# A change to a kernel

A Trainium2 kernel in Tile. Each change is traced through the code before it is run; then its result is given, and at the end why.

## The inputs

From the reference program:

~~~python
D_MODEL = 1024
BATCH = 1
SEQ = 128
DEPTH = 2
DEC_BATCH = 1
DEC_SEQ = 512
PAST_LEN = 128
GRID_W = 64
HEAD_DIM = 64
N_EVEN = (DEPTH + 1) // 2
N_ODD = DEPTH // 2
H_A = 8
Q_RANK = 256
KV_RANK = 128
NOPE_A = 64
ROPE_A = 32
V_A = 64
QK_A = NOPE_A + ROPE_A
H_B = 8
NA_ROWS = 8
NA_COLS = 16
H_C = 8
KV_C = 2
H_D = 8
KV_D = 2
SWA_HALF = 128
QBLOCK = 128
ROPE_THETA = 10000.0
EPS = 1e-6
NEG_INF = -1e30
EVEN_SPLITS = (Q_RANK, KV_RANK, ROPE_A, H_A * V_A, H_B * HEAD_DIM, H_B * HEAD_DIM, H_B * HEAD_DIM, H_B * HEAD_DIM)
EVEN_IN = sum(EVEN_SPLITS)
EVEN_MIX = H_A * V_A + H_B * HEAD_DIM
ODD_SPLITS = (H_C * HEAD_DIM, KV_C * HEAD_DIM, KV_C * HEAD_DIM, H_C * HEAD_DIM, H_D * HEAD_DIM, KV_D * HEAD_DIM, KV_D * HEAD_DIM, H_D * HEAD_DIM)
ODD_IN = sum(ODD_SPLITS)
ODD_MIX = H_C * HEAD_DIM + H_D * HEAD_DIM
kernel_name = 'hybrid_diffusion_prefix_trunk_step'
~~~

The reference program's inputs, by name, type and shape:

~~~text
x_prompt: float32 [1, 128, 1024]
x_sample: float32 [1, 512, 1024]
cache_mla_ckv: float32 [1, 1, 128, 128]
cache_mla_krope: float32 [1, 1, 128, 32]
cache_na_k: float32 [1, 1, 8, 128, 64]
cache_na_v: float32 [1, 1, 8, 128, 64]
cache_gqa_k: float32 [1, 1, 2, 128, 64]
cache_gqa_v: float32 [1, 1, 2, 128, 64]
cache_swa_k: float32 [1, 1, 2, 128, 64]
cache_swa_v: float32 [1, 1, 2, 128, 64]
c: float32 [1, 1024]
c_ctx: float32 [1024]
norm_g: float32 [2, 1024]
w_mod: float32 [2, 1024, 3072]
b_mod: float32 [2, 3072]
w_in_even: float32 [1, 1024, 2976]
mla_qa_g: float32 [1, 256]
w_q_up: float32 [1, 256, 768]
mla_kva_g: float32 [1, 128]
w_kv_up: float32 [1, 128, 1024]
mla_q_g: float32 [1, 96]
mla_k_g: float32 [1, 96]
na_q_g: float32 [1, 64]
na_k_g: float32 [1, 64]
na_rpb: float32 [1, 8, 15, 31]
w_out_even: float32 [1, 1024, 1024]
w_in_odd: float32 [1, 1024, 2560]
gqa_q_g: float32 [1, 64]
gqa_k_g: float32 [1, 64]
swa_q_g: float32 [1, 64]
swa_k_g: float32 [1, 64]
swa_sink: float32 [1, 8]
w_out_odd: float32 [1, 1024, 1024]
~~~

## The kernel

This version passes the check below. Parts that the changes do not touch are left out, as marked.

~~~python
from contextlib import ExitStack
import numpy as np
import concourse.bass as bass
import concourse.tile as tile
from concourse import mybir
from concourse._compat import with_exitstack
F32 = mybir.dt.float32
F32R = mybir.dt.float32r
AF = mybir.ActivationFunctionType
OP = mybir.AluOpType
AX = mybir.AxisListType
PSUM = bass.MemoryType.PSUM
DRAM = bass.MemoryType.DRAM
D = 1024
EPS = 1e-6
BIG = 1e30
BB = (2900, 2950, 2600, 2950)
EFILL = 3750
BUDA = 1040
CF0, CF1 = 6000, 3250
BUDC0, BUDC1 = 2000, 1900
BUDD0, BUDD = 950, 1100
NGD = 2
NW, NRAW = 9, 4
C_G, C_B, C_NAQ, C_NAK, C_MQ, C_MK, N_COLS = 0, 16, 64, 65, 66, 67, 68
R_QA, R_KVA, R_NAK, R_MQ, R_MK = 0, 256, 384, 512, 576
R_GQ, R_GK, R_SQ, R_SK, R_SINK, N_ROWS = 640, 768, 896, 1024, 1152, 1160
@with_exitstack
def trunk_kernel(ctx: ExitStack, tc: tile.TileContext, a: dict):
    nc = tc.nc
    V, S, G, T = nc.vector, nc.scalar, nc.gpsimd, nc.tensor
    dma = nc.sync.dma_start
    def pool(name, side="left", bufs=1, space=None):
        kw = dict(name=name, bufs=bufs, reuse_waits="tile")
        if space is not None:
            kw["space"] = space
        else:
            kw["side"] = side
        return tc.alloc_tile_pool(**kw)
    psum = pool("psum", space=PSUM)
    def ps_s():
        return psum.tile([128, 2, 512], F32, tag="S", name="ps_s", bufs=2)
    def ps_t():
        return psum.tile([128, 512], F32, tag="T", name="ps_t", bufs=4)
    def f32(ap):
        return ap.bitcast(F32)
    const = pool("const")
    wp = pool("wp")
    ident = const.tile([128, 128], F32, name="ident")
    cols = const.tile([128, N_COLS], F32, name="cols")
    cT = const.tile([128, 8, 2], F32, name="cT")
    sc = const.tile([128, 8, 32], F32, name="sc")
    bs1 = const.tile([128, 16], F32, name="bs1")
    modS = const.tile([128, 2, 8, 2], F32, name="modS")
    modB = const.tile([128, 2, 8, 2], F32, name="modB")
    modG = const.tile([128, 2, 8, 2], F32, name="modG")
    gcol = const.tile([128, 4], F32, name="gcol")
    S.preload_act_table_set("natural_log_exp_and_others")
    dma(out=cT, in_=a["cT"])
    dma(out=cols, in_=a["cols"])
    dma(out=ident, in_=a["ident"])
    V.memset(sc, 0.0)
    ce = const.tile([128, 8, 2], F32, name="ce")
# ... lines 64 to 74 left out
    epsc = const.tile([128, 1], F32, name="epsc")
    V.memset(epsc, EPS)
    def rstd(p, ss, n, d, nm, bias=None):
        w = p.tile([128, n], F32, tag="rw" + nm, name="rw", bufs=2)
        y = p.tile([128, n], F32, tag="ry" + nm, name="ry", bufs=2)
        t = p.tile([128, n], F32, tag="rt" + nm, name="rt", bufs=2)
        S.activation(out=y, in_=ss, func=AF.Ln, scale=1.0 / d, bias=epsc if bias is None else bias)
        if bias is None:
            V.tensor_scalar(out=w, in0=ss, scalar1=-0.5 / d, scalar2=-0.5 * EPS, op0=OP.mult, op1=OP.add)
        else:
            V.tensor_scalar(out=w, in0=ss, scalar1=1.0 / d, scalar2=bias, op0=OP.mult, op1=OP.add)
            V.tensor_scalar(out=w, in0=w, scalar1=-0.5, scalar2=None, op0=OP.mult)
        hold["act"] = S.activation(out=y, in_=y, func=AF.Exp, scale=-0.5).ins
        if n == 1:
            V.scalar_tensor_tensor(out=t, in0=y, scalar=y, in1=w, op0=OP.mult, op1=OP.mult)
        else:
            V.tensor_tensor(out=t, in0=y, in1=y, op=OP.mult)
            V.tensor_tensor(out=t, in0=t, in1=w, op=OP.mult)
        V.scalar_tensor_tensor(out=y, in0=t, scalar=1.5, in1=y, op0=OP.add, op1=OP.mult)
        return y
    def seg(src, off, n, nseg=1, stride=0):
        X = src.shape[1]
        def f(k):
            return bass.AP(tensor=src.tensor, offset=src.offset + k * 128 * X + off,
                           ap=[[X, 128], [stride, nseg], [1, n]])
        return f
    we, wo = a["w_in_even"], a["w_in_odd"]
# ... lines 102 to 114 left out
    EARLY = (range(4, 8), range(4))
    LATE = (range(4), range(4, 8))
    def wo_pieces(l):
        return [("WO%d%d" % (l, hf), k) for ks in (EARLY[l], LATE[l]) for hf in range(2) for k in ks]
    pieces = [(c, k) for c in ("BP0", "BP1", "BP2", "BP3", "E0", "GA") for k in range(8)] + wo_pieces(0)
    pieces += [(c, k) for c in ("C1", "GC", "C2", "D1", "GD") for k in range(8)] + wo_pieces(1)
    raws, W = {}, {}
    st = {"load": 0, "conv": 0}
    def load_raw():
        i = st["load"]
        if i >= len(pieces):
            return
        st["load"] += 1
        c, k = pieces[i]
        f, ns, n = chunks[c]
        if i < 8:
            t = sp.tile([128, 512], F32, tag="raw0", name="raw0", bufs=8)
        else:
            t = wp.tile([128, 512], F32, tag="raw", name="raw", bufs=NRAW)
        hold["raw"] = dma(out=t[:, 0:ns * n].rearrange("p (s n) -> p s n", s=ns), in_=f(k)).ins
        raws[i] = t
    hold = {}
    def split_w(dst_hi, dst_lo, src, i):
        S.activation(out=dst_hi, in_=src, func=AF.Copy)
        (V if i % 2 else G).tensor_tensor(out=dst_lo, in0=src, in1=f32(dst_hi), op=OP.subtract)
    def after(key, f):
        with tc.issue_after(hold[key]):
            f()
    wextra = []
    def wtile():
        if wextra:
            p, nm, left = wextra[0]
            wextra[0] = (p, nm, left - 1)
            if left == 1:
                wextra.pop(0)
            return p.tile([128, 2, 512], F32R, name="%s%d" % (nm, left))
        return wp.tile([128, 2, 512], F32R, tag="W", name="W", bufs=NW)
    def conv(odd=None):
        i = st["conv"]
        if i >= len(pieces):
            return
        st["conv"] += 1
        c, k = pieces[i]
        _, ns, n = chunks[c]
        w = ns * n
        t = wtile()
        r = raws.pop(i)
        split_w(t[:, 0, 0:w], t[:, 1, 0:w], r[:, 0:w], i if odd is None else odd)
        W[c, k] = t
        if i >= 8:
            load_raw()
    PASS = ((0, 0), (0, 1), (1, 0))
    def wmod_load(p, l, c0s, n, bufs):
        t = p.tile([128, 8, len(c0s) * n], F32, tag="wm", name="wm", bufs=bufs)
        src = a["w_mod"]
        for i, c0 in enumerate(c0s):
            hold["wm"] = dma(out=t[:, :, i * n:(i + 1) * n],
                in_=bass.AP(tensor=src.tensor, offset=src.offset + l * D * 3 * D + c0,
                            ap=[[3 * D, 128], [128 * 3 * D, 8], [1, n]])).ins
        return t
    def matvec(wm, n, out, ps):
        for r in range(2):
            for g in range(4):
                T.matmul(ps[32 * g:32 * g + 32, 0:n], lhsT=sc[:, 4 * r + g, :], rhs=wm[:, 4 * r + g, 0:n],
                         start=(r == 0), stop=(r == 1))
        S.activation(out=out, in_=ps[:, 0:n], func=AF.Copy)
    def mod_cols(p, ms, ps):
        for u in range(2):
            T.transpose(ps[:, 128 * u:128 * u + 128], ms[:, 128 * u:128 * u + 128], ident)
        mc = p.tile([128, 2, 2], F32, tag="mc", name="mc", bufs=2)
        V.tensor_reduce(out=mc, in_=ps[:, 0:256].rearrange("p (u g v) -> p u v g", u=2, g=4)[:, :, 0:2], axis=AX.X, op=OP.add)
        return mc
    def mod_T(l, j, p, ms, ps):
        mc = mod_cols(p, ms, ps)
        V.tensor_scalar(out=modS[:, l, j, :], in0=mc[:, 0], scalar1=bs1[:, 8 * l + j:8 * l + j + 1],
                        scalar2=cols[:, C_G + 8 * l + j:C_G + 8 * l + j + 1], op0=OP.add, op1=OP.mult)
        V.tensor_scalar(out=modB[:, l, j, :], in0=mc[:, 1], scalar1=cols[:, C_B + 24 * l + j:C_B + 24 * l + j + 1],
                        scalar2=None, op0=OP.add)
    def mod_G(l, i, p, ms, ps):
        mc = mod_cols(p, ms, ps)
        for u in range(2):
            j = 2 * i + u
            V.tensor_scalar(out=modG[:, l, j, :], in0=mc[:, u],
                            scalar1=cols[:, C_B + 24 * l + 16 + j:C_B + 24 * l + 17 + j], scalar2=None, op0=OP.add)
    def gate_rows(l, p, which):
        gb = p.tile([128, 1024], F32, name="gb%d" % which)
        for h in range(2):
            ps = ps_t()
            for i in range(4):
                T.transpose(ps[:, 128 * i:128 * i + 128], modG[:, l, 4 * h + i, which:which + 1].to_broadcast([128, 128]),
                            ident)
            copy_ps(gb[:, 512 * h:512 * h + 512], ps)
        return gb
    def xrow(x, t, perm):
        if t == 4:
            return a["x_prompt"]
        src = a["x_sample"]
        if perm:
            return bass.AP(tensor=src.tensor, offset=src.offset + 16 * t * D, ap=[[D, 16], [64 * D, 8], [1, D]])
        return src[128 * t:128 * t + 128, :]
    def norm_rows(p, x):
        j = p.tile([128, 1024], F32, tag="junk", name="junk", bufs=1)
        ss = p.tile([128, 1], F32, tag="nss", name="nss", bufs=2)
        S.activation(out=j, in_=x, func=AF.Square, accum_out=ss)
        r = rstd(p, ss, 1, D, "n")
        V.tensor_scalar(out=x, in0=x, scalar1=r, scalar2=None, op0=OP.mult)
    def h_evac(hT, l, j, n0, n, ps, p, v, mix=False):
        sc_, sh_ = modS[:, l, j, v:v + 1], modB[:, l, j, v:v + 1]
        hi, lo = hT[:, j, 0, n0:n0 + n], hT[:, j, 1, n0:n0 + n]
        hold["h"] = S.activation(out=hi, in_=ps, func=AF.Identity, scale=sc_, bias=sh_).ins
        t = p.tile([128, n], F32, tag="h32_%d" % n, name="h32", bufs=2)
        if mix and j % 2:
            S.activation(out=t, in_=ps, func=AF.Identity, scale=sc_, bias=sh_)
        else:
            V.tensor_scalar(out=t, in0=ps, scalar1=sc_, scalar2=sh_, op0=OP.mult, op1=OP.add)
        (V if mix and j % 2 or l == 0 and j == 7 else G).tensor_tensor(out=lo, in0=t, in1=f32(hi), op=OP.subtract)
    def tok_units(hT, t, c, c0, c1, post, last):
        box = {}
        def unit(k0):
            def f():
                if k0 == 0:
                    box["ps"] = ps_t()
                ps = box["ps"]
                for k in (k0, k0 + 1):
                    for i, (x, y) in enumerate(PASS):
                        T.matmul(ps[:, 0:c1 - c0], lhsT=hT[:, k, x, 128 * t:128 * t + 128],
                                 rhs=W[c, k][:, y, c0:c1], start=(k == 0 and i == 0), stop=(k == 7 and i == 2))
                if last:
                    conv()
                    conv()
                if k0 == 6:
                    post(t, ps)
            return f
        return [(6 * (c1 - c0) / 2.4, unit(k)) for k in (0, 2, 4, 6)]
    def gate_units(hT, c, c0, dst, p, last, bufs=2):
        box = {}
        def unit(hf, k0):
            def f():
                if hf == 0 and k0 == 0:
                    box["g"] = dst()
                if k0 == 0:
                    box["ps"] = ps_t()
                ps, g = box["ps"], box["g"]
                for k in (k0, k0 + 1):
                    for i, (x, y) in enumerate(PASS):
                        T.matmul(ps[:, 0:320], lhsT=W[c, k][:, x, c0:c0 + 128],
                                 rhs=hT[:, k, y, 320 * hf:320 * hf + 320],
                                 start=(k == 0 and i == 0), stop=(k == 7 and i == 2))
                if last and hf == 1:
                    conv()
                    conv()
                if k0 == 6:
                    gs = g[:, 320 * hf:320 * hf + 320]
                    e = p.tile([128, 320], F32, tag="ge", name="ge", bufs=bufs)
                    S.activation(out=e, in_=ps[:, 0:320], func=AF.Exp, scale=-1.0)
                    S.activation(out=e, in_=e, func=AF.Ln, bias=1.0)
                    S.activation(out=e, in_=e, func=AF.Exp, scale=-1.0)
                    V.tensor_tensor(out=gs, in0=ps[:, 0:320], in1=e, op=OP.mult)
            return f
        return [(6 * 320 / 2.4, unit(hf, k)) for hf in range(2) for k in (0, 2, 4, 6)]
    filler = []
    credit = [0.0]
    def fill(ns):
        credit[0] += ns
        while filler and credit[0] > 0:
            c, f = filler.pop(0)
            f()
            credit[0] -= c
    def drain():
        fill(1e9)
        credit[0] = 0.0
    def emit(units):
        for _, f in units:
            f()
    evn = [0]
    def copy_ps(out, in_):
        evn[0] += 1
        if evn[0] % 2:
            V.tensor_copy(out, in_)
        else:
            S.activation(out=out, in_=in_, func=AF.Copy)
    def softmax_fin(P, den, n, w):
        V.reciprocal(out=den, in_=den)
        G.tensor_tensor(out=P, in0=P, in1=den[:, :, None].to_broadcast([128, n, w]), op=OP.mult)
    def gate_mul(y, o, g, perm):
        if perm:
            V.tensor_tensor(out=y.rearrange("p (r c) -> p c r", r=8), in0=o.rearrange("p (c r) -> p c r", r=8),
                            in1=g.rearrange("p (c r) -> p c r", r=8), op=OP.mult)
        else:
            V.tensor_tensor(out=y, in0=o, in1=g, op=OP.mult)
    BANDS = ((0, 3, 0, 768), (0, 4, 3, 256), (2, 6, 8, 384), (3, 6, 12, 0))
    def band_pair(p, Q, KH, KL, Vt, nb, sink, y, g, perm, budget, mid=None, late=False, pre=None):
        Ps, PT = {}, {}
        rden = p.tile([128, 4, 128], F32, tag="rden", name="rden", bufs=1) if late else None
        for e in range(2):
            PT[e] = p.tile([128, 15, 128], F32, tag="PT", name="PT", bufs=2)
        def scores(j):
# ... lines 312 to 318 left out
            for e in range(2):
                T.matmul(s[:, e, 0:w], lhsT=Q[e][:, qs], rhs=KH[e][:, 128 * b0:128 * b1], start=True, stop=False)
            for e in range(2):
                T.matmul(s[:, e, 0:w], lhsT=Q[e][:, qs], rhs=KL[e][:, 128 * b0:128 * b1], start=False, stop=True)
            P = p.tile([128, 2, 512], F32, tag="P", name="P", bufs=3)
            m = p.tile([128, 2], F32, tag="m", name="m", bufs=4)
            den = p.tile([128, 2], F32, tag="den", name="den", bufs=4)
# ... lines 326 to 341 left out
            if sink is not None:
                es = p.tile([128, 2], F32, tag="es", name="es", bufs=4)
# ... lines 344 to 359 left out
        def transp(j):
            P, w = Ps.pop(j)
            if j == 4:
# ... lines 363 to 365 left out
                pt = p.tile([128, 256], F32, tag="PTp", name="PTp", bufs=1)
# ... lines 367 to 374 left out
        def prompt_out(pt):
            ps = ps_t()
            for e in range(2):
                T.matmul(ps[64 * e:64 * e + 64, 0:128], lhsT=Vt("p", e), rhs=pt[:, 128 * e:128 * e + 128],
                         start=True, stop=True)
            V.tensor_tensor(out=y(512, 640), in0=ps[:, 0:128], in1=g[:, 512:640], op=OP.mult)
        def norm_gate():
            ps = ps_t()
            for j in range(4):
                T.transpose(ps[:, 128 * j:128 * j + 128], rden[:, j], ident)
            V.tensor_tensor(out=g[:, 0:512], in0=ps, in1=g[:, 0:512], op=OP.mult)
        def out():
            o = ps_t()
            parts = (("c", 0, 2, 0), ("c", 11, 2, 256), (0, 1, 2, 0), (1, 2, 3, 0), (2, 6, 3, 128), (3, 10, 2, 256))
            for i, (kc, i0, nj, q0) in enumerate(parts):
                for e in range(2):
                    T.matmul(o[64 * e:64 * e + 64, q0:q0 + 128 * nj], lhsT=Vt(kc, e),
                             rhs=PT[e][:, i0:i0 + 3 * (nj - 1) + 1:3, :], start=(i == 0), stop=(i == len(parts) - 1),
                             skip_group_check=True)
            gate_mul(y(0, 512), o, g[:, 0:512], perm)
        scores(4)
# ... lines 396 to 419 left out
    class Full:
        def __init__(self, p, npair, prep, score, Vt, y, gates, g0, perm, budget, tail=None):
            self.__dict__.update(locals())
            self.P, self.PT, self.Pp = {}, {}, {}
        def gate(self, i):
            return self.gates[self.g0 + i]
        def s_step(self, h, t):
# ... lines 427 to 429 left out
            P = p.tile([128, 640], F32, tag="P", name="P", bufs=4)
            m = p.tile([128, 1], F32, tag="m", name="m", bufs=4)
            den = p.tile([128, 1], F32, tag="den", name="den", bufs=4)
# ... lines 433 to 438 left out
        def p_step(self, i):
# ... lines 440 to 443 left out
            P = p.tile([128, 2, 128], F32, tag="Pp", name="Pp", bufs=1)
            m = p.tile([128, 2], F32, tag="mp", name="mp", bufs=2)
            den = p.tile([128, 2], F32, tag="denp", name="denp", bufs=2)
# ... lines 447 to 452 left out
        def t_step(self, h, t):
            p = self.p
            if t == 0:
                self.PT[h] = p.tile([128, 5, 512], F32, tag="PT", name="PT", bufs=2)
            PT = self.PT[h]
            P = self.P[h, t]
# ... lines 459 to 467 left out
        def pt_step(self, i):
            p = self.p
            P = self.Pp.pop(i)
# ... lines 471 to 473 left out
            pt = p.tile([128, 256], F32, tag="PTp", name="PTp", bufs=1)
            copy_ps(pt, ps[:, 0:256])
            ps = ps_t()
            for e in range(2):
                T.matmul(ps[64 * e:64 * e + 64, 0:128], lhsT=self.Vt(4, 2 * i + e), rhs=pt[:, 128 * e:128 * e + 128],
                         start=True, stop=True)
            V.tensor_tensor(out=self.y[i][:, 512:640], in0=ps[:, 0:128], in1=self.gate(i)[:, 512:640], op=OP.mult)
        def out(self, i):
            o = ps_t()
            for kc in range(5):
                for e in range(2):
                    T.matmul(o[64 * e:64 * e + 64, :], lhsT=self.Vt(kc if kc < 4 else 5, 2 * i + e),
                             rhs=self.PT[2 * i + e][:, kc, :], start=(kc == 0), stop=(kc == 4))
            gate_mul(self.y[i][:, 0:512], o, self.gate(i)[:, 0:512], self.perm)
        def run(self):
# ... lines 489 to 491 left out
            LAG = 2
# ... lines 493 to 515 left out
    def hi_lo(p, hi, lo, src, gain=None):
        if gain is None:
            S.activation(out=hi, in_=src, func=AF.Copy)
            V.tensor_tensor(out=lo, in0=src, in1=f32(hi), op=OP.subtract)
        else:
            S.activation(out=hi, in_=src, func=AF.Copy, scale=gain)
            V.scalar_tensor_tensor(out=lo, in0=src, scalar=gain, in1=f32(hi), op0=OP.mult, op1=OP.subtract)
    def acopy(out, in_, gain=None):
        if gain is None:
            S.activation(out=out, in_=in_, func=AF.Copy)
        else:
            S.activation(out=out, in_=in_, func=AF.Copy, scale=gain)
    def lo_of(out, src, hi, gain=None):
        if gain is None:
            V.tensor_tensor(out=out, in0=src, in1=f32(hi), op=OP.subtract)
        else:
            V.scalar_tensor_tensor(out=out, in0=src, scalar=gain, in1=f32(hi), op0=OP.mult, op1=OP.subtract)
    def q_stack(Q, e, ps, c0, c1, gain):
        a0, a1 = 64 * e, 64 * e + 64
        b0, b1 = 64 - 64 * e, 128 - 64 * e
        gn = None if gain is None else gain[a0:a1]
        acopy(Q[a0:a1, c0:c1], ps[a0:a1], gn)
        lo_of(Q[b0:b1, c0:c1], ps[a0:a1], Q[a0:a1, c0:c1], gn)
    def k_dup(K, e, dst, src, gain=None):
        a0, a1 = 64 * e, 64 * e + 64
        gn = None if gain is None else gain[a0:a1]
        for h0 in (0, 64):
            acopy(dst(K[h0:h0 + 64]), src[a0:a1], gn)
    def transposes(ps, srcs):
        for i, s in enumerate(srcs):
            w = s.shape[1]
            T.transpose(ps[0:w, 128 * i:128 * i + 128], s, ident)
# ... lines 548 to 550 left out
    hT = hp.tile([128, 8, 2, 640], F32R, name="hT")
    yAt = y0.tile([128, 4, 640], F32, name="yAt")
    yBt = yBp.tile([128, 4, 640], F32, name="yBt")
    upraw = yAt.rearrange("p a n -> p (a n)")
    yA = [yAt[:, i, :] for i in range(4)]
    yB = [yBt[:, i, :] for i in range(4)]
    gA = []
    gB = []
    def new_gB():
        gB.append(bp.tile([128, 640], F32, tag="gB", name="gB", bufs=2))
        return gB[-1]
    def new_gA():
        gA.append(ga.tile([128, 640], F32, tag="gA", name="gA", bufs=4))
        return gA[-1]
    sp = pool("start")
    wms = {}
    def start_load(q):
        wms[q] = wmod_load(sp, 0, (1024 + 256 * q, 256 * q), 256, 3)
    xs = []
    for t in range(5):
        x = sp.tile([128, 1024], F32, name="x%d" % t)
        dma(out=x, in_=xrow(None, t, True))
        xs.append(x)
    for q in range(4):
        start_load(q)
        load_raw()
        load_raw()
    for _ in range(NRAW):
        load_raw()
    for t in range(5):
        norm_rows(sp, xs[t])
    def start_mod(q):
        ps, pc = ps_t(), ps_t()
        ms = sp.tile([128, 512], F32, tag="ms", name="ms", bufs=2)
        matvec(wms.pop(q), 512, ms, ps)
        for u in range(4):
            T.transpose(pc[:, 128 * u:128 * u + 128], ms[:, 128 * u:128 * u + 128], ident)
        mc = sp.tile([128, 4, 2], F32, tag="mc", name="mc", bufs=2)
        V.tensor_reduce(out=mc, in_=pc.rearrange("p (u g v) -> p u v g", u=4, g=4)[:, :, 0:2], axis=AX.X, op=OP.add)
        for i in range(2):
            j = 2 * q + i
            V.tensor_scalar(out=modS[:, 0, j, :], in0=mc[:, i], scalar1=bs1[:, j:j + 1],
                            scalar2=cols[:, C_G + j:C_G + j + 1], op0=OP.add, op1=OP.mult)
            V.tensor_scalar(out=modB[:, 0, j, :], in0=mc[:, 2 + i], scalar1=cols[:, C_B + j:C_B + j + 1],
                            scalar2=None, op0=OP.add)
    def start_h(j):
        pa, pb = ps_t(), ps_t()
        for t in range(4):
            T.transpose(pa[:, 128 * t:128 * t + 128], xs[t][:, 128 * j:128 * j + 128], ident)
        T.transpose(pb[:, 0:128], xs[4][:, 128 * j:128 * j + 128], ident)
        h_evac(hT, 0, j, 0, 512, pa, sp, 0)
        h_evac(hT, 0, j, 512, 128, pb[:, 0:128], sp, 1)
    acc = [ps_s(), ps_s(), ps_t()]
    accs = [acc[0][:, 0], acc[0][:, 1], acc[1][:, 0], acc[1][:, 1], acc[2]]
    def start_proj(j):
        for i, (x, y) in enumerate(PASS):
            for t in range(5):
                T.matmul(accs[t][:, 0:384], lhsT=hT[:, j, x, 128 * t:128 * t + 128], rhs=W["BP0", j][:, y, 0:384],
                         start=(j == 0 and i == 0), stop=(j == 7 and i == 2), skip_group_check=True)
    def start_proj_last():
        for t in range(5):
            for i, (x, y) in enumerate(PASS):
                T.matmul(accs[t][:, 0:384], lhsT=hT[:, 7, x, 128 * t:128 * t + 128], rhs=W["BP0", 7][:, y, 0:384],
                         start=False, stop=(i == 2), skip_group_check=True)
    for j in range(8):
        if j % 2 == 0:
            start_mod(j // 2)
        start_h(j)
        conv()
        if j > 0:
            start_proj(j - 1)
    start_proj_last()
    for _ in range(NW - 8):
        conv()
    sp.release()
    e0p = pool("e0p", side="right")
    bp = pool("bp")
    naK = bp.tile([128, 4, 128], F32, name="naK")
    naV = bp.tile([128, 512], F32, name="naV")
    maskB = bp.tile([128, 896], F32, name="maskB")
    nakrow = bp.tile([128, 128], F32, name="nakrow")
    rows = a["rows"]
    KLB = [bp.tile([128, 896], F32R, name="KLB%d" % e) for e in range(2)]
    for e in range(2):
        G.memset(f32(KLB[e])[64 - 64 * e:128 - 64 * e, :], 0.0)
    def brow(t, r0, n):
        dma(out=t, in_=bass.AP(tensor=rows.tensor, offset=rows.offset + r0, ap=[[0, 128], [1, n]]))
    dma(out=naK, in_=a["nakT"])
    dma(out=naV, in_=a["nav"])
    dma(out=maskB, in_=a["maskB"])
    brow(nakrow, R_NAK, 128)
    qk, vv = {}, {}
    def b_new(p):
        qk[p] = bp.tile([128, 5, 256], F32, tag="qk", name="qk", bufs=1)
        vv[p] = bp.tile([128, 5, 128], F32, tag="vv", name="vv", bufs=2)
    def b_cache(p):
        kn = bp.tile([128, 128], F32, tag="kn", name="kn", bufs=1)
        G.tensor_tensor(out=kn, in0=qk[p][:, 4, 128:256], in1=nakrow, op=OP.mult)
        dma(out=a["new_na_k"][2 * p:2 * p + 2].rearrange("h t d -> t h d"),
            in_=kn.rearrange("t (h d) -> t h d", h=2))
        dma(out=a["new_na_v"][2 * p:2 * p + 2].rearrange("h t d -> t h d"),
            in_=vv[p][:, 4, :].rearrange("t (h d) -> t h d", h=2))
    def b_post(p):
        def f(t, ps):
            S.activation(out=vv[p][:, t, :], in_=ps[:, 256:384], func=AF.Copy)
            q = qk[p][:, t, :]
            V.tensor_copy(q, ps[:, 0:256])
            sq = bp.tile([128, 256], F32, tag="sq", name="sq", bufs=2)
            S.activation(out=sq, in_=q, func=AF.Square)
            ss = bp.tile([128, 4], F32, tag="ss", name="ss", bufs=2)
            V.tensor_reduce(out=ss, in_=sq.rearrange("p (h d) -> p h d", h=4), axis=AX.X, op=OP.add)
            r = rstd(bp, ss, 4, 64, "b")
            qv = q.rearrange("p (h d) -> p h d", h=4)
            G.tensor_tensor(out=qv, in0=qv, in1=r[:, :, None].to_broadcast([128, 4, 64]), op=OP.mult)
            if t == 4:
                b_cache(p)
        return f
    def b_prep(p):
        gq, gk = gcol[:, 0:1], gcol[:, 1:2]
        Q, KH = [], []
        for e in range(2):
            Q.append(bp.tile([128, 640], F32R, tag="Q", name="Q", bufs=2))
            KH.append(bp.tile([128, 896], F32R, tag="KH", name="KH", bufs=2))
# ... lines 674 to 693 left out
    def b_bias(p):
        nb = []
        for e in range(2):
            r = bp.tile([128, 384], F32, tag="rpb", name="rpb", bufs=2)
            dma(out=r, in_=a["rpbT"][2 * p + e])
            t = bp.tile([128, 1152], F32, tag="nb", name="nb", bufs=2)
# ... lines 700 to 703 left out
            G.tensor_tensor(out=t[:, 896:1152], in0=maskB[:, 640:896], in1=r[:, 128:384], op=OP.subtract)
            nb.append(t)
        return nb
    erow = e0p.tile([128, 384], F32, name="erow")
    kr = e0p.tile([128, 6, 32], F32, name="kr")
    lats = {}
    def e0_post(t, ps):
        j = bp.tile([128, 256], F32, tag="sq", name="sq", bufs=2)
        ss = e0p.tile([128, 2], F32, tag="ess2", name="ess2", bufs=2)
        S.activation(out=j, in_=ps[:, 0:256], func=AF.Square, scale=1.0 / 16, accum_out=ss[:, 0:1])
        S.activation(out=j[:, 0:128], in_=ps[:, 256:384], func=AF.Square, scale=128 ** -0.5, accum_out=ss[:, 1:2])
        S.activation(out=kr[:, t, :], in_=ps[:, 384:416], func=AF.Copy)
        r = rstd(e0p, ss, 2, 1, "l")
        l = e0p.tile([128, 384], F32, tag="lat", name="lat", bufs=5)
        V.scalar_tensor_tensor(out=l[:, 0:256], in0=ps[:, 0:256], scalar=r[:, 0:1], in1=erow[:, 0:256],
                               op0=OP.mult, op1=OP.mult)
        V.scalar_tensor_tensor(out=l[:, 256:384], in0=ps[:, 256:384], scalar=r[:, 1:2], in1=erow[:, 256:384],
                               op0=OP.mult, op1=OP.mult)
        if t == 4:
            dma(out=a["new_mla_ckv"], in_=l[:, 256:384])
            dma(out=a["new_mla_krope"], in_=kr[:, 4, :])
        lats[t] = l
    with tc.issue_after(hold["raw"]):
        brow(erow, R_QA, 384)
        dma(out=kr[:, 5, :], in_=a["krope_c"])
        dma(out=upraw[:, 0:1024], in_=a["w_kv_up"])
        for k in range(2):
            dma(out=upraw[:, 1024 + 768 * k:1792 + 768 * k], in_=a["w_q_up"][128 * k:128 * k + 128, :])
    b_new(0)
    sq0 = bp.tile([128, 5, 256], F32, tag="PT", name="sq0", bufs=2)
    ss0 = bp.tile([128, 20], F32, name="ss0")
# ... lines 735 to 739 left out
    r0 = rstd(bp, ss0, 20, 64, "b0")
    hold0 = hold["act"]
    for z, t0, n in groups:
        holdn = V.tensor_tensor(out=qk[0][:, t0:t0 + n].rearrange("p t (h d) -> p t h d", d=64),
                        in0=z[:, :, 0:256].rearrange("p t (h d) -> p t h d", d=64),
                        in1=r0[:, 4 * t0:4 * (t0 + n)].rearrange("p (t h) -> p t h", h=4)[:, :, :, None].to_broadcast([128, n, 4, 64]),
                        op=OP.mult).ins
    for z, t0, n in groups:
        S.activation(out=vv[0][:, t0:t0 + n], in_=z[:, :, 256:384], func=AF.Copy)
    b_cache(0)
    for p in range(4):
        if p == 0:
            u = gate_units(hT, "BP%d" % p, 384, new_gB, bp, True)
            with tc.issue_after(holdn):
                emit(u[:-4])
            with tc.issue_after(hold0), tc.issue_after(holdn):
                emit(u[-4:])
        nb = b_bias(p)
        prep = b_prep(p)
        if p > 0:
            emit(gate_units(hT, "BP%d" % p, 384, new_gB, bp, True))
        if p < 3:
            b_new(p + 1)
# ... lines 763 to 767 left out
        def Vt(kc, e, p=p):
            if kc == "c":
                return naV[:, 128 * p + 64 * e:128 * p + 64 * e + 64]
            return vv[p][:, 4 if kc == "p" else kc, 64 * e:64 * e + 64]
        band_pair(bp, *prep, Vt, nb, None, lambda c0, c1, p=p: yB[p][:, c0:c1], gB[p], True, BB[p])
        drain()
    bp.release()
    ga = pool("ga")
    at = pool("at")
    Aq = at.tile([128, 5, 8, 96], F32, name="Aq")
    Ak = at.tile([128, 6, 8, 96], F32, name="Ak")
    Av = at.tile([128, 6, 8, 64], F32, name="Av")
    ep = pool("ep")
    wq = ep.tile([128, 2, 2, 768], F32R, name="wq")
    wkv = ep.tile([128, 2, 1024], F32R, name="wkv")
    ropeE = ep.tile([128, 2, 5, 32], F32, name="ropeE")
    tabs = ep.tile([128, 4, 5, 32], F32, name="tabs")
    krow = ep.tile([128, 128], F32, name="krow")
    ckT = ep.tile([128, 128], F32, name="ckT")
    ck2 = ep.tile([128, 2, 128], F32R, name="ck2")
    dma(out=ropeE, in_=a["ropeE"])
    brow(krow, R_MQ, 128)
    dma(out=ckT, in_=a["ckvT"])
    for i in range(4):
        base, r0 = ropeE[:, i % 2], (i // 2) * 64 + (i % 2) * 32
        G.tensor_tensor(out=tabs[:, i], in0=base, in1=krow[:, None, r0:r0 + 32].to_broadcast([128, 5, 32]), op=OP.mult)
    split_w(wkv[:, 0, :], wkv[:, 1, :], upraw[:, 0:1024], 0)
    for k in range(2):
        split_w(wq[:, k, 0, :], wq[:, k, 1, :], upraw[:, 1024 + 768 * k:1792 + 768 * k], 1)
    hi_lo(ep, ck2[:, 0, :], ck2[:, 1, :], ckT)
    krs = ep.tile([128, 6], F32, name="krs")
    def e_rope_k(t):
        j = ep.tile([128, 32], F32, tag="kj", name="kj", bufs=2)
        S.activation(out=j, in_=kr[:, t, :], func=AF.Square, accum_out=krs[:, t:t + 1])
        V.tensor_scalar(out=krs[:, t:t + 1], in0=krs[:, t:t + 1], scalar1=1.0 / 96, scalar2=EPS, op0=OP.mult, op1=OP.add)
        rot = ep.tile([128, 32], F32, tag="rot", name="rot", bufs=2)
        tt = min(t, 4)
        V.tensor_tensor(out=rot, in0=kr[:, t, :], in1=tabs[:, 2, tt, :], op=OP.mult)
        if t < 4:
            m2 = ep.tile([128, 32], F32, tag="m2", name="m2", bufs=2)
            V.tensor_tensor(out=m2[:, 0:16], in0=kr[:, t, 16:32], in1=tabs[:, 3, tt, 0:16], op=OP.mult)
            V.tensor_tensor(out=m2[:, 16:32], in0=kr[:, t, 0:16], in1=tabs[:, 3, tt, 16:32], op=OP.mult)
            V.tensor_tensor(out=rot, in0=rot, in1=m2, op=OP.add)
        return rot
    def e_kv(t, lhs):
        ps = ps_s()
        for u in range(2):
            for i, (x, y) in enumerate(PASS):
                hold["mm"] = T.matmul(ps[:, u, :], lhsT=lhs(x), rhs=wkv[:, y, 512 * u:512 * u + 512], start=(i == 0),
                                      stop=(i == 2)).ins
        rot = e_rope_k(t)
        pv = ps.rearrange("p u (h x) -> p (u h) x", x=128)
        V.tensor_copy(Ak[:, t, :, 0:64], pv[:, :, 0:64])
        S.activation(out=Av[:, t], in_=pv[:, :, 64:128], func=AF.Copy)
        sq = ep.tile([128, 8, 96], F32, tag="esq", name="esq", bufs=1)
        S.activation(out=sq[:, :, 0:64], in_=pv[:, :, 0:64], func=AF.Square)
        ss = ep.tile([128, 8], F32, tag="ess", name="ess", bufs=2)
# ... lines 825 to 830 left out
    def e_q(t, LT):
# ... lines 832 to 839 left out
        sq = ep.tile([128, 8, 96], F32, tag="esq", name="esq", bufs=1)
# ... lines 841 to 843 left out
        ss = ep.tile([128, 8], F32, tag="ess", name="ess", bufs=2)
# ... lines 845 to 852 left out
        m1 = ep.tile([128, 8, 32], F32, tag="qm1", name="qm1", bufs=1)
        m2 = ep.tile([128, 8, 32], F32, tag="qm2", name="qm2", bufs=1)
# ... lines 855 to 859 left out
    def e_up(t):
        l = lats.pop(t)
        ps = ps_t()
        transposes(ps, [l[:, 128 * i:128 * i + 128] for i in range(3)])
        LT = ep.tile([128, 2, 384], F32R, tag="LT", name="LT", bufs=1)
        hi_lo(ep, LT[:, 0, :], LT[:, 1, :], ps[:, 0:384])
        e_q(t, LT)
        e_kv(t, lambda x: LT[:, x, 256:384])
# ... lines 868 to 874 left out
    tail = gate_units(hT, "GA", 384, new_gA, ep, False, 1)
    after("mm", lambda: emit(tail))
    after("act", lambda: [conv() for _ in range(8)])
    ep.release()
    e0p.release()
    hp.release()
    ap = pool("ap")
    partd = pool("partd", space=DRAM)
    parts = [partd.tile([640, 1024], F32, name="part%d" % l) for l in range(2)]
    def split_y(p, yt, src, t, i):
        r = S.activation(out=yt[:, :, 0, :], in_=src[:, :, 128 * t:128 * t + 128], func=AF.Copy).ins
        (V if i % 2 else G).tensor_tensor(out=yt[:, :, 1, :], in0=src[:, :, 128 * t:128 * t + 128],
                                          in1=f32(yt[:, :, 0, :]), op=OP.subtract)
        return r
    def part_units(l, src, p):
        out = []
        for t in range(5):
            for hf in range(2):
                box = {}
                def unit(u, t=t, hf=hf, box=box):
                    def f():
                        if u == 0:
                            if hf == 0:
                                yts[t] = p.tile([128, 4, 2, 128], F32R, tag="ytp", name="ytp", bufs=2)
                                split_y(p, yts[t], src, t, t)
                            box["ps"] = ps_t()
                        ps = box["ps"]
                        for i in (2 * u, 2 * u + 1):
                            k = EARLY[l][i]
                            for j, (x, y) in enumerate(PASS):
                                T.matmul(ps, lhsT=yts[t][:, i, x, :], rhs=W["WO%d%d" % (l, hf), k][:, y, :],
                                         start=(i == 0 and j == 0), stop=(i == 3 and j == 2))
                            if t == 4:
                                conv()
                        if u == 1:
                            c = p.tile([128, 512], F32, tag="part", name="part", bufs=2)
                            copy_ps(c, ps)
                            dma(out=parts[l][128 * t:128 * t + 128, 512 * hf:512 * hf + 512], in_=c)
# ... lines 913 to 916 left out
    def mod_units(p, l, what):
        out = []
        for i in range(4 if what == "gate" else 8):
            box = {}
            def ld(i=i, box=box):
                if what == "gate":
                    box["wm"] = wmod_load(p, l, (2048 + 256 * i,), 256, 2)
                else:
                    box["wm"] = wmod_load(p, l, (1024 + 128 * i, 128 * i), 128, 2)
            def mv(i=i, box=box):
                box["ms"] = p.tile([128, 256], F32, tag="ms", name="ms", bufs=2)
                matvec(box["wm"], 256, box["ms"], ps_t())
            def tr(i=i, box=box):
                (mod_G if what == "gate" else mod_T)(l, i, p, box["ms"], ps_t())
            out.append((ld, mv, tr))
        return out
    mods = mod_units(ap, 0, "gate") + mod_units(ap, 1, "ss") + mod_units(ap, 1, "gate")
    mods[0][0]()
    mods[1][0]()
    for i, (ld, mv, tr) in enumerate(mods):
        def f(i=i, mv=mv):
            mv()
            if i + 2 < len(mods):
                mods[i + 2][0]()
        filler += [(1000, f), (250, tr)]
    AK = {}
    gmq, gmk = gcol[:, 2:3], gcol[:, 3:4]
    def a_prep(h):
        H = ap.tile([96, 11 * 128], F32R, tag="AH", name="AH", bufs=2)
        L = ap.tile([96, 11 * 128], F32R, tag="AL", name="AL", bufs=2)
        p1, p2 = ps_t(), ps_t()
        transposes(p1, [Ak[:, t, h, :] for t in range(4)])
        hi_lo(ap, H[:, 0:512], L[:, 0:512], p1[0:96], gmk[0:96])
        transposes(p2, [Aq[:, t, h, :] for t in range(4)])
        hi_lo(ap, H[:, 768:1280], L[:, 768:1280], p2[0:96], gmq[0:96])
        p3 = ps_t()
        transposes(p3, [Ak[:, 5, h, :], Ak[:, 4, h, :], Aq[:, 4, h, :]])
        hi_lo(ap, H[:, 512:768], L[:, 512:768], p3[0:96, 0:256], gmk[0:96])
        hi_lo(ap, H[:, 1280:1408], L[:, 1280:1408], p3[0:96, 256:384], gmq[0:96])
        AK[h] = (H, L)
    def a_score(h, t, s):
        t_ = AK[h]
        if t == 4:
            for i, (x, y) in enumerate(PASS):
                T.matmul(s, lhsT=t_[x][:, 1280:1408], rhs=t_[y][:, 640:768], start=(i == 0), stop=(i == 2))
            return
        for i, (x, y) in enumerate(PASS):
            for u in range(2):
                T.matmul(s[:, u, 0:320], lhsT=t_[x][:, 768 + 128 * t:896 + 128 * t], rhs=t_[y][:, 320 * u:320 * u + 320],
                         start=(i == 0), stop=(i == 2))
# ... lines 967 to 974 left out
    def out_proj(l, src, p, xin, start, half, done):
        ysp, xres, pres, gbs = {}, {}, {}, []
        def split(t):
            ysp[t] = p.tile([128, 4, 2, 128], F32R, tag="yt", name="yt", bufs=2 if l else 3)
            split_y(p, ysp[t], src, t, t + 1)
        def load(t):
            q = ldp if l or t % 2 == 0 else p
            x = q.tile([128, 1024], F32, tag="xres", name="xres", bufs=5 if l else 1)
            dma(out=x, in_=xin(t))
            xres[t] = x
            x = q.tile([128, 1024], F32, tag="pres", name="pres", bufs=5 if l else 1)
            dma(out=x, in_=parts[l][128 * t:128 * t + 128, :])
            pres[t] = x
            if t == 0:
                return
            G.tensor_tensor(out=x, in0=x, in1=gbs[int(t == 4)], op=OP.mult)
            hold["x"] = G.tensor_tensor(out=xres[t], in0=xres[t], in1=x, op=OP.add).ins
# ... lines 992 to 1000 left out
        for t in range(5):
# ... lines 1002 to 1007 left out
            for hf in range(2):
# ... lines 1009 to 1014 left out
                tmp = p.tile([128, 512], F32, tag="otmp", name="otmp", bufs=1)
# ... lines 1016 to 1030 left out
    hT1 = hp.tile([128, 8, 2, 640], F32R, name="hT1")
    x1d = pool("x1d", space=DRAM)
    x1 = x1d.tile([640, 1024], F32, name="x1")
# ... lines 1034 to 1036 left out
    ropeO = cp1.tile([128, 2, 5, 64], F32, name="ropeO")
    orow = cp1.tile([128, 520], F32, name="orow")
    nsink = cp1.tile([128, 8], F32, name="nsink")
    qscale = cp1.tile([128, 1], F32, name="qscale")
    kvC = cp1.tile([128, 5, 256], F32, name="kvC")
    V.memset(qscale, -(64 ** -0.5))
    gC, gD = [], []
    def new_g(lst):
        def f():
            lst.append(cp.tile([128, 640], F32, tag="g", name="g", bufs=4))
            return lst[-1]
        return f
    otabs = {}
    def tables(i):
        t = cp1.tile([128, 2, 5, 64], F32, tag="tab%d" % (i % 2), name="tab", bufs=1)
        for u in range(2):
            r0 = 128 * i + 64 * u
            G.tensor_tensor(out=t[:, u], in0=ropeO[:, u], in1=orow[:, None, r0:r0 + 64].to_broadcast([128, 5, 64]),
                            op=OP.mult)
        otabs[i] = t
    def rope_o(m1, m2, x, n, t, tab):
        def tb(u, c0, c1):
            return tab[:, u, t, None, c0:c1].to_broadcast([128, n, c1 - c0])
        V.tensor_tensor(out=m1, in0=x, in1=tb(0, 0, 64), op=OP.mult)
        if t < 4:
            for i in range(2):
                V.tensor_tensor(out=m2[:, :, 32 * i:32 * i + 32], in0=x[:, :, 32 - 32 * i:64 - 32 * i],
                                in1=tb(1, 32 * i, 32 * i + 32), op=OP.mult)
    def norm_rope(t, ps, parts):
        n = sum(x[0] for x in parts)
        sq = cp1.tile([128, 6, 64], F32, tag="sq", name="sq", bufs=1)
        m1 = cp1.tile([128, 6, 64], F32, tag="m1", name="m1", bufs=1)
        m2 = cp1.tile([128, 6, 64], F32, tag="m2", name="m2", bufs=1)
        S.activation(out=sq[:, 0:n], in_=heads(ps[:, 0:64 * n]), func=AF.Square)
        h = 0
        for k, tab, _ in parts:
            rope_o(m1[:, h:h + k], m2[:, h:h + k], heads(ps[:, 64 * h:64 * (h + k)]), k, t, tab)
            h += k
        ss = cp1.tile([128, 8], F32, tag="ss", name="ss", bufs=2)
# ... lines 1076 to 1080 left out
        for k, _, dst in parts:
# ... lines 1082 to 1084 left out
    def new_qt(p, bufs):
        return p.tile([128, 5, 256], F32, tag="qt", name="qt", bufs=bufs)
    def heads(z):
        return z.rearrange("p (h d) -> p h d", d=64)
    def kv_out(kv, kname, vname):
        for nm, c0 in ((kname, 0), (vname, 128)):
            dma(out=a[nm].rearrange("h t d -> t h d"), in_=heads(kv[:, 4, c0:c0 + 128]))
    def cpost(qdst, kv, gq, gk, names):
        def f(t, ps):
            acopy(kv[:, t, 128:256], ps[:, 384:512])
            norm_rope(t, ps, ((4, otabs[gq], heads(qdst[:, t, :])), (2, otabs[gk], heads(kv[:, t, 0:128]))))
            if t == 4:
                kv_out(kv, *names)
        return f
    def dpost(dsts):
        def f(t, ps):
            for i, d in enumerate(dsts):
                norm_rope(t, ps[:, 256 * i:256 * i + 256], ((4, otabs[2], heads(d[:, t, :])),))
        return f
    def q_prep(src, i):
        Q = [cp.tile([128, 640], F32R, tag="Q", name="Q", bufs=4) for _ in range(2)]
        pq, pp = ps_t(), ps_t()
        transposes(pq, [src[:, t, 128 * i:128 * i + 128] for t in range(4)])
        transposes(pp, [src[:, 4, 128 * i:128 * i + 128]])
        for e in range(2):
            q_stack(Q[e], e, pq, 0, 512, qscale)
            q_stack(Q[e], e, pp[:, 0:128], 512, 640, qscale)
        return Q
    def k_prep(kv, ctx_k, front):
        KH = [cp.tile([128, 896], F32R, tag="KH", name="KH", bufs=2) for _ in range(2)]
        KL = [cp.tile([128, 896], F32R, tag="KL", name="KL", bufs=2) for _ in range(2)]
# ... lines 1116 to 1129 left out
    def l1_start():
        dma(out=ropeO, in_=a["ropeO"])
        brow(orow, R_GQ, 520)
        V.tensor_scalar(out=nsink, in0=orow[:, 512:520], scalar1=-1.0, scalar2=None, op0=OP.mult)
        after("x", lambda: [tables(i) for i in range(2)])
    def l1_half(t, hf, x):
        if hf == 0:
            xns[t] = (op.tile([128, 1024], F32, tag="xn", name="xn", bufs=3),
                      op.tile([128, 2], F32, tag="nss2", name="nss2", bufs=2))
        cs = slice(512 * hf, 512 * hf + 512)
        r = S.activation(out=xns[t][0][:, cs], in_=x[:, cs], func=AF.Square, accum_out=xns[t][1][:, hf:hf + 1])
        if (t, hf) == (0, 1):
            hold["sq"] = r.ins
            after("sq", lambda: [conv(1) for _ in range(3)])
    def l1_norm(t, x):
        dma(out=x1[128 * t:128 * t + 128, :], in_=x)
        xn, ss2 = xns.pop(t)
        ss = op.tile([128, 1], F32, tag="nss", name="nss", bufs=2)
        V.tensor_tensor(out=ss, in0=ss2[:, 0:1], in1=ss2[:, 1:2], op=OP.add)
        r = rstd(op, ss, 1, D, "n")
        hold["xn"] = V.tensor_scalar(out=xn, in0=x, scalar1=r, scalar2=None, op0=OP.mult).ins
        if t == 0:
            with tc.issue_after(hold["xn"]), tc.issue_after(hold["act"]):
                for _ in range(4):
                    conv(1)
        pend.append((t, xn))
    def l1_h():
        t, xn = pend.pop(0)
        v = int(t == 4)
        for q in range(2):
            ps = ps_t()
            for i in range(4):
                j = 4 * q + i
                T.transpose(ps[:, 128 * i:128 * i + 128], xn[:, 128 * j:128 * j + 128], ident)
            for i in range(4):
                h_evac(hT1, 1, 4 * q + i, 128 * t, 128, ps[:, 128 * i:128 * i + 128], op, v, True)
    pend = []
    def l1_c1(t):
        emit(tok_units(hT1, t, "C1", 0, 512, cpost(qc[0], kvC, 0, 1, ("new_gqa_k", "new_gqa_v")), False))
    def l1_done(t, x):
        l1_norm(t, x)
        if len(pend) > 2:
            l1_h()
        if t > 2:
            l1_c1(t - 3)
# ... lines 1175 to 1185 left out
    ctxk = cp.tile([128, 2, 128], F32, name="ctxk")
    ctxv = cp.tile([128, 2, 128], F32, name="ctxv")
    kvD = cp.tile([128, 5, 256], F32, name="kvD")
    dma(out=ctxk[:, 0, :], in_=a["gkT"])
    dma(out=ctxk[:, 1, :], in_=a["skT"])
    dma(out=ctxv[:, 0, :], in_=a["gv"])
    dma(out=ctxv[:, 1, :], in_=a["sv"])
# ... lines 1193 to 1204 left out
    def c_score(h, t, s):
        kvh, q = h // 4, Qc[h]
        qs = slice(128 * t, 128 * t + 128)
        if t == 4:
            T.matmul(s, lhsT=q[:, qs], rhs=KHc[kvh][:, 768:896], start=True, stop=False)
            T.matmul(s, lhsT=q[:, qs], rhs=KLc[kvh][:, 768:896], start=False, stop=True)
            return
        for u in range(2):
            T.matmul(s[:, u, 0:320], lhsT=q[:, qs], rhs=KHc[kvh][:, 128 + 320 * u:448 + 320 * u], start=True, stop=False)
        for u in range(2):
            T.matmul(s[:, u, 0:320], lhsT=q[:, qs], rhs=KLc[kvh][:, 128 + 320 * u:448 + 320 * u], start=False, stop=True)
    def Vc(kc, h):
        c0 = 64 * (h // 4)
        if kc == 5:
            return ctxv[:, 0, c0:c0 + 64]
        return kvC[:, kc, 128 + c0:192 + c0]
    def c_half(i, budget, tail):
        def prep(h):
            if h % 2 == 0 and 4 * i + h not in Qc:
                Qc[4 * i + h], Qc[4 * i + h + 1] = q_prep(qc[i], h // 2)
        Full(c2, 2, prep, lambda h, t, s: c_score(4 * i + h, t, s), lambda kc, h: Vc(kc, 4 * i + h),
             [yCt[:, 2 * i + j, :] for j in range(2)], gC, 2 * i, False, budget, tail).run()
# ... lines 1227 to 1239 left out
    dma(out=maskD, in_=a["maskD"])
# ... lines 1241 to 1246 left out
    def d_start():
        drain()
        hp.release()
        wx2 = pool("wx2")
        y1d = pool("y1d")
        dp = pool("dp")
        wextra.append((wx2, "Wd", 3))
        yd.extend((y1d.tile([128, 4, 640], F32, name="yDt"), dp, y1d, wx2))
        for _ in range(3):
            conv()
        filler.extend(part_units(1, yCt, dp))
    for p in range(4):
        def Vt(kc, e, p=p):
            c0 = 64 * (p // 2)
            if kc == "c":
                return ctxv[:, 1, c0:c0 + 64]
            return kvD[:, 4 if kc == "p" else kc, 128 + c0:192 + c0]
        def mid(p=p):
            if p < 3:
                nxt.append(q_prep(qd[(p + 1) // 2], (p + 1) % 2))
# ... lines 1267 to 1277 left out
    def l1_out(t, hf, x):
        cs = slice(512 * hf, 512 * hf + 512)
        dma(out=a["y_prompt"][:, cs] if t == 4 else a["y_sample"][128 * t:128 * t + 128, cs], in_=x[:, cs])
# ... lines 1281 to 1283 left out
_OUTS = [("y_prompt", (128, 1024)), ("y_sample", (512, 1024)), ("new_mla_ckv", (128, 128)), ("new_mla_krope", (128, 32)),
         ("new_na_k", (8, 128, 64)), ("new_na_v", (8, 128, 64)), ("new_gqa_k", (2, 128, 64)), ("new_gqa_v", (2, 128, 64)),
         ("new_swa_k", (2, 128, 64)), ("new_swa_v", (2, 128, 64))]
_SHAPES = [(1, 128, 1024), (1, 512, 1024), (1, 1, 128, 128), (1, 1, 128, 32), (1, 1, 8, 128, 64), (1, 1, 8, 128, 64),
           (1, 1, 2, 128, 64), (1, 1, 2, 128, 64), (1, 1, 2, 128, 64), (1, 1, 2, 128, 64)]
def _constants():
    out = {"ident": np.eye(128, dtype=np.float32)}
    def rope(rot, perm):
# ... lines 1292 to 1300 left out
        C = np.concatenate([c, c], -1).reshape(4, 128, rot)
        Z = np.concatenate([-s, s], -1).reshape(4, 128, rot)
# ... lines 1303 to 1321 left out
def kernel(**inputs):
# ... lines 1323 to 1328 left out
    A = _constants()
# ... lines 1330 to 1364 left out
    for name, v in A.items():
        v = ca(v)
        arrays["in_" + name] = v
        args[name] = nc.dram_tensor("in_" + name, v.shape, _mybir.dt.from_np(v.dtype), kind="ExternalInput").ap()
    for name, shape in _OUTS:
        args[name] = nc.dram_tensor("out_" + name, shape, F32, kind="ExternalOutput").ap()
# ... lines 1371 to 1375 left out
~~~

## The check

Each version is built for the chip and then run in the instruction-level simulator with its race detector on. The run must end, and the outputs must be finite and agree with the reference within bounds. A version can fail by a data race, a semaphore race, a deadlock, NaN or inf, wrong values, a read of memory that it has not written, or a refusal by the build. The simulator fills memory that was never written with NaN and refuses most reads of bytes that still belong to an earlier tile. Tile gives a tile its slot at its first write; tiles of one tag take their slots in the order in which the code first writes them, while other ready work may be reordered; a deadlock over slots is found when the kernel is built. The race detector takes semaphore waits and drains, with what follows from them, as order. Queue order serves between TensorE's matmuls and transposes, except in the row-tile case below; on another engine it does not order a compute instruction's write after an earlier compute instruction's read, whatever the distance. It also counts as data races, when nothing orders them, two engines on one PSUM bank and 32-partition quadrant, reads included; two matmuls from different row tiles of one tiling mode into one bank and quadrant; and two Pool instructions in which different Q7 cores both read or both write the same 16 partitions, the cores being counted from each operand's start partition. A wait on an engine's compute instruction covers its earlier compute instructions. Most reads of SBUF or PSUM bytes last written under another tensor's name are refused, padding included.

## Change 1, to the kernel above

~~~diff
--- before.py
+++ after.py
@@ -127,8 +127,8 @@
         st["load"] += 1
         c, k = pieces[i]
         f, ns, n = chunks[c]
-        if i < 8:
-            t = sp.tile([128, 512], F32, tag="raw0", name="raw0", bufs=8)
+        if NRAW <= i < 8:
+            t = yBt.rearrange("p a n -> p (a n)")[:, 512 * (i - NRAW):512 * (i - NRAW) + 512]
         else:
             t = wp.tile([128, 512], F32, tag="raw", name="raw", bufs=NRAW)
         hold["raw"] = dma(out=t[:, 0:ns * n].rearrange("p (s n) -> p s n", s=ns), in_=f(k)).ins
@@ -161,7 +161,9 @@
         r = raws.pop(i)
         split_w(t[:, 0, 0:w], t[:, 1, 0:w], r[:, 0:w], i if odd is None else odd)
         W[c, k] = t
-        if i >= 8:
+        if i < 4:
+            after("raw", load_raw)
+        elif i >= 8:
             load_raw()
     PASS = ((0, 0), (0, 1), (1, 0))
     def wmod_load(p, l, c0s, n, bufs):
@@ -213,7 +215,7 @@
             return bass.AP(tensor=src.tensor, offset=src.offset + 16 * t * D, ap=[[D, 16], [64 * D, 8], [1, D]])
         return src[128 * t:128 * t + 128, :]
     def norm_rows(p, x):
-        j = p.tile([128, 1024], F32, tag="junk", name="junk", bufs=1)
+        j = yBt.rearrange("p a n -> p (a n)")[:, 1536:2560]
         ss = p.tile([128, 1], F32, tag="nss", name="nss", bufs=2)
         S.activation(out=j, in_=x, func=AF.Square, accum_out=ss)
         r = rstd(p, ss, 1, D, "n")
@@ -565,19 +567,26 @@
     sp = pool("start")
     wms = {}
     def start_load(q):
-        wms[q] = wmod_load(sp, 0, (1024 + 256 * q, 256 * q), 256, 3)
-    xs = []
-    for t in range(5):
-        x = sp.tile([128, 1024], F32, name="x%d" % t)
-        dma(out=x, in_=xrow(None, t, True))
-        xs.append(x)
+        wms[q] = wmod_load(sp, 0, (1024 + 256 * q, 256 * q), 256, 4)
+    xl = sp.tile([128, 4, 1024], F32, name="xl")
+    xp = sp.tile([128, 1024], F32, name="xp")
+    xs = [xl[:, t, :] for t in range(4)] + [xp]
+    dma(out=xp, in_=xrow(None, 4, True))
+    src = a["x_sample"]
+    for r in range(8):
+        dma(out=xl[r::8], in_=bass.AP(tensor=src.tensor, offset=src.offset + 64 * r * D, ap=[[D, 16], [16 * D, 4], [1, D]]))
     for q in range(4):
-        start_load(q)
-        load_raw()
-        load_raw()
-    for _ in range(NRAW):
-        load_raw()
-    for t in range(5):
+        if q == 1:
+            start_load(q)
+        if q < 2:
+            load_raw()
+            load_raw()
+        if q != 1:
+            start_load(q)
+        if q >= 2:
+            load_raw()
+            load_raw()
+    for t in (4, 0, 1, 2, 3):
         norm_rows(sp, xs[t])
     def start_mod(q):
         ps, pc = ps_t(), ps_t()
@@ -616,7 +625,7 @@
         if j % 2 == 0:
             start_mod(j // 2)
         start_h(j)
-        conv()
+        after("h", conv)
         if j > 0:
             start_proj(j - 1)
     start_proj_last()
@@ -648,8 +657,8 @@
         G.tensor_tensor(out=kn, in0=qk[p][:, 4, 128:256], in1=nakrow, op=OP.mult)
         dma(out=a["new_na_k"][2 * p:2 * p + 2].rearrange("h t d -> t h d"),
             in_=kn.rearrange("t (h d) -> t h d", h=2))
-        dma(out=a["new_na_v"][2 * p:2 * p + 2].rearrange("h t d -> t h d"),
-            in_=vv[p][:, 4, :].rearrange("t (h d) -> t h d", h=2))
+        hold["nav"] = dma(out=a["new_na_v"][2 * p:2 * p + 2].rearrange("h t d -> t h d"),
+                          in_=vv[p][:, 4, :].rearrange("t (h d) -> t h d", h=2)).ins
     def b_post(p):
         def f(t, ps):
             S.activation(out=vv[p][:, t, :], in_=ps[:, 256:384], func=AF.Copy)
@@ -723,12 +732,6 @@
             dma(out=a["new_mla_ckv"], in_=l[:, 256:384])
             dma(out=a["new_mla_krope"], in_=kr[:, 4, :])
         lats[t] = l
-    with tc.issue_after(hold["raw"]):
-        brow(erow, R_QA, 384)
-        dma(out=kr[:, 5, :], in_=a["krope_c"])
-        dma(out=upraw[:, 0:1024], in_=a["w_kv_up"])
-        for k in range(2):
-            dma(out=upraw[:, 1024 + 768 * k:1792 + 768 * k], in_=a["w_q_up"][128 * k:128 * k + 128, :])
     b_new(0)
     sq0 = bp.tile([128, 5, 256], F32, tag="PT", name="sq0", bufs=2)
     ss0 = bp.tile([128, 20], F32, name="ss0")
@@ -747,6 +750,12 @@
     for z, t0, n in groups:
         S.activation(out=vv[0][:, t0:t0 + n], in_=z[:, :, 256:384], func=AF.Copy)
     b_cache(0)
+    with tc.issue_after(hold["nav"]):
+        brow(erow, R_QA, 384)
+        dma(out=kr[:, 5, :], in_=a["krope_c"])
+        dma(out=upraw[:, 0:1024], in_=a["w_kv_up"])
+        for k in range(2):
+            dma(out=upraw[:, 1024 + 768 * k:1792 + 768 * k], in_=a["w_q_up"][128 * k:128 * k + 128, :])
     for p in range(4):
         if p == 0:
             u = gate_units(hT, "BP%d" % p, 384, new_gB, bp, True)
~~~

### Trace

1. Hunks in diff order.
- `load_raw`: pieces 0 to 3 use the `raw` tag of `wp` (4 slots). Pieces 4 to 7 use 512-column slices of flattened `yBt`. Tag `raw0` goes.
- `conv`: for `i < 4` it calls `load_raw` through `after("raw", ...)`; 4 to 7 load nothing; from 8 on it is as before.
- `norm_rows`: the junk output becomes `yBt` flat columns 1536 to 2560; tag `junk` goes.
- Start block: `wm` bufs 3 to 4; `xs` becomes views of `xl [128, 4, 1024]` plus `xp`; 8 strided DMAs fill `xl`; the load order changes; the extra NRAW loads go; norms run 4, 0, 1, 2, 3.
- Start loop: `after("h", conv)`.
- `b_cache`: records `hold["nav"]`.
- The loads of `erow`, `kr`, `upraw` move after `b_cache(0)` and are tied to `nav`.

2. Raw slices by hand, with NRAW = 4. The line is `[:, 512 * (i - NRAW):512 * (i - NRAW) + 512]`. Piece 4 takes columns 0 to 512, piece 5 takes 512 to 1024, piece 6 takes 1024 to 1536, piece 7 takes 1536 to 2048. `yBt` is `[128, 4, 640]`, so its flat width is 2560 and every slice is in bounds. The DMA writes F32 into an SBUF F32 tile, which is legal.

3. Order of those loads. q=0: `load_raw` twice (0, 1), then `start_load(0)`. q=1: `start_load(1)`, then 2, 3. q=2: `start_load(2)`, then 4, 5. q=3: `start_load(3)`, then 6, 7. After the loop `st["load"]` is 8. All eight loads therefore stand in the code before `for t in (4, 0, 1, 2, 3): norm_rows(sp, xs[t])`.

4. Does the junk output meet a live slice? `j = yBt.rearrange("p a n -> p (a n)")[:, 1536:2560]` is 1024 columns wide, and `S.activation(out=j, in_=x, func=AF.Square, accum_out=ss)` writes all of them. Columns 1536 to 2048 are exactly the slice of piece 7. Four slices need 2048 columns and the junk needs 1024, which is 3072 against 2560, so 512 must be shared.

5. Is piece 7 consumed before the junk writes? Its only reader is the `conv` with `i = 7`. `conv` is called in the `for j in range(8)` loop, once per trip: trip 0 takes piece 0, trip 4 piece 4, trip 7 piece 7. That loop comes after all five `norm_rows` calls. Tile takes dependencies from the traced order on overlapping bytes. The first junk write comes after the DMA of piece 7, each later one after the one before, and the read of `conv` 7 comes after the last one. No reordering is free to move that read ahead of the writes. Nothing reloads piece 7: `st["load"]` only goes up.

6. What does `conv` 7 read? `raws.pop(7)` is the `yBt` slice, and `split_w` reads `r[:, 0:w]`. The line that fixes `w` is left out (`chunks`), but the readers bound it: `start_proj_last` reads `W["BP0", 7][:, y, 0:384]` and `gate_units(hT, "BP0", 384, ...)` reads columns 384 to 512. Hence the piece spans 512 columns. All of them then hold the squares of the first 512 columns of sample row tile 3, the last norm run. The squares are taken of `x` before the in-place scaling; they are finite and nonnegative and have no relation to `w_in_even`.

7. Where does it go? Chunk k=7 of `BP0` is the last eighth of the contraction for q, k, v and gate of head pair 0. `vv[0][:, 4, :]` goes to `new_na_v` directly and `qk[0]` to `new_na_k` through the norm. `start_proj_last` multiplies the wrong high and low parts into all five accumulators. The split itself is consistent, so the product is the exact projection with a wrong weight block. This gives a large finite difference in `new_na_v`, and it carries on into the layer outputs.

8. Would the simulator stop it earlier as another tile's data? Both the DMA and the junk write go under the name `yBt`, and the bytes are written. There is no unwritten read and no foreign name, so that refusal does not apply. Is it a race? The accesses overlap on tracked bytes, and the waits between SyncE's DMA, ScalarE and the reader are generated. They are ordered, only in an order that destroys the weights.

9. `xl` loads: `xl[r::8]` gives partitions r + 8c for c in 0 to 15, shape [16, 4, 1024]. Source `offset + 64 * r * D` with `[[D, 16], [16 * D, 4], [1, D]]` reads token 64r + c + 16t. The old form at partition 8c + r read 16t + c + 64r. These are equal. The stride sits in dim 0, which the Trainium skill's DMA page names as the dimension a DMA takes its partition from. For r = 0 to 7 the eight sets cover 128 partitions, so `xl` is fully written before `norm_rows` and the transposes.

10. Raw tag: slots are filled by 0, 1, 2, 3, then by 8 after `conv` 0 reads piece 0, and so on to 11 after `conv` 3. `conv` 8, in the `NW - 8` loop, loads 12. First writes in one tag follow code order, and each waits only for an earlier `conv`. `after("raw", ...)` points to the previous raw DMA on the same queue, which is already issued by then. No cycle appears.

11. `after("h", conv)`: `hold["h"]` is the last high-part activation of `h_evac` for the same j. The edge binds only ScalarE's copy behind it, and that activation needs `start_mod` and the transposes, none of which need this trip's `conv`; `start_proj(j - 1)` uses an earlier piece. It closes.

12. Moved loads: `hold["nav"]` is set inside `b_cache(0)` immediately before the block. `erow` is first read by `e0_post`, `upraw` by `split_w` after `bp.release()`, and `kr[:, 5]` by `e_rope_k`; the printed calls of these come later. `yBt` is next written by `band_pair` through `yB[p]`, after `conv` 4 to 7 have read it, as tracked dependencies. It closes.

13. Space: `raw0` (16 KiB) and `junk` (4 KiB) go, one `wm` buffer of 8 × 512 × 4 = 16 KiB is added, and the x tiles stay at 20 KiB. The start pool shrinks by 4 KiB per partition, so the sum still fits.

14. Forecast: the build and the ordering checks are expected to go through, and the outputs should be finite. The fault that is certain on every schedule is the overlap of columns 1536 to 2048: the norm's junk squares replace `BP0` piece 7 between its load and its `conv`. The comparison with the reference should fail, first visible in `new_na_v` and in everything built on head pair 0.

Verdict before the run: it gives wrong values (chance of passing: 4 in 100).

### Result

The version produced NaN or inf.

~~~text
NonfiniteError: dt.float32@ps_t_620_set:[[512, 128], [1, 320]]_acted has 8508 nonfinite elements, 20.771484375%
~~~

## Trying a fix

Steps 4 to 7. `ps_t_620` read as 128 × 320 fits `gate_units`; 8508 of 40960 elements are nonfinite. Squares standing in for `BP0` piece 7 likely make some sums so negative that `AF.Exp` with `scale=-1.0` overflows. The junk needs other idle bytes: `upraw` has 2560 columns, unused until later.

~~~diff
--- before.py
+++ after.py
@@ -216,5 +216,5 @@
         return src[128 * t:128 * t + 128, :]
     def norm_rows(p, x):
-        j = yBt.rearrange("p a n -> p (a n)")[:, 1536:2560]
+        j = upraw[:, 0:1024]
         ss = p.tile([128, 1], F32, tag="nss", name="nss", bufs=2)
         S.activation(out=j, in_=x, func=AF.Square, accum_out=ss)
~~~

The squares now land in `yAt`, while pieces 4 to 7 keep their 2048 columns of `yBt`, so `conv` 7 reads real weights. `upraw` is defined before `norm_rows` is called, and its weight loads come after `b_cache(0)`; they overwrite the junk behind tracked waits. No space is added. The remaining risk is a second fault hidden so far, in the strided `xl` loads or the issue edges, or a left-out use of `yAt`; both look unlikely. Chance of passing: 88 in 100.

The patched version passed the check.

The run confirms that separating the junk from piece 7 suffices for the check; it does not show which sum overflowed, and the patched version was not run on a chip. The patch cures the fault. It gives up the junk's place in `yBt` and makes the load of `upraw[:, 0:1024]` wait for the squares. A `junk` tile in `sp` would also do, for 4 KiB per partition.

## Why change 1 failed

The deciding rule: where two writes to the same bytes are ordered, the last one before the read fixes the value. Tracked waits keep that order and do not restore the loaded weights. Before the change the separate tags `junk` and `raw0` kept the two apart.

A chip would read the same overwritten weights and give wrong results, though an infinite exponential might pass through Ln and Exp to a finite gate (not run).

The trace in hindsight. The overlap was found in steps 4 to 7; the outcome went wrong in steps 7 and 14. Step 7 ends with "This gives a large finite difference in `new_na_v`", which may hold for that output, a copy of the projection, but leaves out the gate; step 14 says "the outputs should be finite". On finiteness, step 6 established only that the squares themselves are finite, and this was carried through the rest of the layer unchecked.

Step 7 even lists the gate of head pair 0, but never opens `gate_units`. Its first `Exp` has no maximum subtracted and no clamp, so a strongly negative sum overflows at once, and the check also fails on a nonfinite intermediate result. Squares of unscaled inputs in place of weights were reason to suspect sums far outside the normal range, though their size is not printed. The counts of the partitions of `xl`, of raw slots and of space, in steps 9, 10 and 13, hold on recounting.

To carry over. When scratch shares bytes with a preloaded operand, compare the column ranges and the order of load, scratch write and read. Once a wrong operand is found, follow it to every operation that can overflow, such as an unguarded `Exp`, before choosing between wrong values and inf.
